# Two-layer trunk of attention, spatial gating and gated delta-rule branches

A Trainium2 kernel in Tile, and a series of changes to it. Each change is traced through the code, then its result is given.

Each of the two layers projects the normalised activations `X`, held as a high and a low fp16 part, with three products per k-block that accumulate in PSUM. `chain` yields the convolution features, gates and delta-rule recurrence of one branch, while `fill` yields the spatial-gating branch, the gate pass `c_gate` and attention; `merge` interleaves the two by credit, and `out_layer` then forms the output and the next `X`. The modulation tiles `AB` and `gg` come from the generator `mod`, of which the prologue draws four steps before `make_h` builds the first `X`. The DRAM tile `cg_d` carries the gates of `c_gate` to `c_final`, and `mix_d` carries the results of the branches to `out_layer`. The order between a read and a write of one tile comes from dependencies recorded as the code touches that tile, so a read gets a dependency only on writes that stand ahead of it in the code.

## The inputs

The reference program's inputs, by name, type and shape:

~~~text
x_prompt: float32 [1, 128, 1024]
x_sample: float32 [1, 1024, 1024]
cache_k: float32 [1, 2, 128, 2, 64]
cache_v: float32 [1, 2, 128, 2, 64]
state_delta: float32 [1, 2, 2, 4, 64, 64]
c: float32 [1, 1024]
c_ctx: float32 [1024]
w_mod: float32 [2, 1024, 3072]
b_mod: float32 [2, 3072]
g_pre: float32 [2, 1024]
w_in: float32 [2, 1024, 3088]
attn_sink: float32 [2, 8]
sgu_ln_g: float32 [2, 256]
sgu_ln_b: float32 [2, 256]
sgu_w: float32 [2, 4, 128, 128]
sgu_b: float32 [2, 4, 128]
gdn_conv_w: float32 [2, 5, 768]
gdn_a_log: float32 [2, 2, 4]
gdn_dt_bias: float32 [2, 2, 4]
gdn_norm_g: float32 [2, 64]
g_post: float32 [2, 1024]
w_out: float32 [2, 1024, 1024]
~~~

## The kernel

This version passes the check below. Parts that the changes do not touch are left out, as marked.

~~~python
import itertools
from contextlib import ExitStack, contextmanager
import numpy as np
import concourse.bass as bass
import concourse.tile as tile
from concourse import mybir
from concourse.masks import make_identity
from concourse._compat import with_exitstack
F32 = mybir.dt.float32
F16 = mybir.dt.float16
BF16 = mybir.dt.bfloat16
AF = mybir.ActivationFunctionType
ALU = mybir.AluOpType
AX = mybir.AxisListType
PSUM = bass.MemoryType.PSUM
DM = 1024
NL = 2
WS = 16.0
IWS = 1.0 / WS
EPS = 1e-6
NEG = -1e30
NT = 9
CTX = 8
C_Q, C_K, C_V, C_AG = 0, 512, 640, 768
C_BU, C_BV, C_BG = 1280, 1536, 1792
C_CQ, C_CK, C_CV, C_AB, C_CG = 2048, 2304, 2560, 2816, 2832
C_PREP, C_SOLVE, C_STEP, SCALE, BOOST = 3.5, 1.9, 1.6, (1.1, 1.0), 0
# ... lines 28 to 36 left out
):
    nc = tc.nc
    V, S_, G, T = nc.vector, nc.scalar, nc.gpsimd, nc.tensor
    dma = nc.sync.dma_start
    def bc(ap, axis, n):
        a = ap.unsqueeze(axis)
        shape = list(a.shape)
        shape[axis] = n
        return a.to_broadcast(shape)
    def pool(name, bufs=1, side=None):
        return tc.tile_pool(name=name, bufs=bufs, side=side, reuse_waits="tile")
    per = ctx.enter_context(tc.tile_pool(name="per", bufs=1))
    dr = ctx.enter_context(tc.tile_pool(name="dr", bufs=1, space=bass.MemoryType.DRAM))
    psm = ctx.enter_context(tc.tile_pool(name="psm", bufs=1, space=PSUM))
    wgp = ctx.enter_context(tc.tile_pool(name="wgp", bufs=2))
    stg = ctx.enter_context(tc.tile_pool(name="stg", bufs=2))
    vec = ctx.enter_context(tc.tile_pool(name="vec", bufs=1))
    ngen = [0]
    def nm(s):
        ngen[0] += 1
        return f"{s}_{ngen[0]}"
    def bank(tag, bufs, cols=512, dt=F32):
        return psm.tile([128, cols], dt, tag=tag, name=nm("ps"), bufs=bufs)
    def psp():
        return bank("p", 2)
    def psa(cols=512, dt=F32):
        return bank("a", 2, cols, dt)
    def psb():
        return bank("b", 1)
    def psw(cols=512, dt=F32):
        return bank("c", 1, cols, dt)
    def psv():
        return bank("v", 1)
    @contextmanager
    def filler():
        at = tc.cur_priority
        tc.cur_priority = at + 40000
        yield
        tc.cur_priority = at
    ident = per.tile([128, 128], F32, name="ident")
    make_identity(nc, ident)
    id16 = per.tile([128, 128], F16, name="id16")
    V.tensor_copy(id16, ident)
    idb = per.tile([128, 128], BF16, name="idb")
    V.tensor_copy(idb, ident)
    CK = per.tile([128, 644], F32, name="CK")
# ... lines 83 to 88 left out
    triIc16 = per.tile([128, 2, 64], F16, name="triIc16")
    mneg = per.tile([128, 2, 64], BF16, name="mneg")
    ctmp = stg.tile([128, 256], F32, tag="st", name="ctmp")
# ... lines 92 to 94 left out
    triL16 = per.tile([128, 2, 128], F16, name="triL16")
    V.tensor_copy(triL16, CK[:, 256:512].rearrange("p (r c) -> p r c", r=2))
    mhalf = per.tile([128, 16], F32, name="mhalf")
    G.memset(mhalf, -0.5)
    ones = per.tile([128, 128], F32, name="ones")
    G.memset(ones, 1.0)
    X = per.tile([128, NT, 8, 2, 128], F16, name="X")
    xs1 = dr.tile([NT * 128, DM], F32, name="xs1")
    zab_d = dr.tile([NT * 128, 16], F32, name="zab_d")
    mix_d = dr.tile([NT, 128, 8, 2, 128], F16, name="mix_d")
    cg_d = dr.tile([2, 128, NT * 128], F32, name="cg_d")
    bdt = [per.tile([128, 2, 128], F32, name=f"bd{i}") for i in range(8)]
# ... lines 107 to 109 left out
    def rsqrt(dst, src, n):
        G.tensor_tensor(dst, src, mhalf[:, 0:n], op=ALU.pow)
    def load_w(src, cols, dst=None):
        if dst is None:
            dst = wgp.tile([128, 8, 2, 256], F16, tag="wg", name=nm("wg"))
        view = src.rearrange("(k p) c -> p k c", p=128)
        for h in range(2):
            st = stg.tile([128, 4, 256], F32, tag="st", name=nm("st"))
# ... lines 118 to 124 left out
    def proj_tok(ps, t, wg, c0=0, n=256):
        i = 0
        for k in range(8):
            for (a, b) in ((0, 0), (0, 1), (1, 0)):
                T.matmul(ps, X[:, t, k, a, :], wg[:, k, b, c0:c0 + n], start=(i == 0), stop=(i == 23))
                i += 1
    def layer_vectors(l):
        rows = stg.tile([96, 128], F32, tag="st", name=nm("rows"))
        dma(rows[0:8], g_pre[l].rearrange("(a b) -> a b", b=128))
        dma(rows[8:16], g_post[l].rearrange("(a b) -> a b", b=128))
        dma(rows[16:40], b_mod[l].rearrange("(a b) -> a b", b=128))
        dma(rows[40:70], gdn_conv_w[l].rearrange("k (a b) -> (k a) b", b=128))
        dma(rows[70:74], sgu_b[l])
        dma(rows[74:75, 0:64], gdn_norm_g[l:l + 1, :])
        dma(rows[74:75, 64:128], gdn_norm_g[l:l + 1, :])
        dma(rows[75:83], c[0].rearrange("(a b) -> a b", b=128))
        dma(rows[83:91], c_ctx.rearrange("(a b) -> a b", b=128))
        ps = psw()
        T.transpose(ps[:, 0:91], rows[0:91, :], ident[0:91, 0:91])
        vt = vec.tile([128, 96], F32, tag="vt", name=nm("vt"), bufs=2)
        V.tensor_copy(vt[:, 0:91], ps[:, 0:91])
        return vt
    def mod_out():
        return (vec.tile([128, 2, 8, 2], F32, tag="AB", name=nm("AB"), bufs=2),
                vec.tile([128, 8, 2], F32, tag="gg", name=nm("gg"), bufs=2))
    def mod(l, vt, mp_, AB, gg, wmp=None):
        th = mp_.tile([128, 16], F32, tag="cth", name=nm("cth"))
        S_.activation(th, vt[:, 75:91], AF.Tanh, scale=0.5)
        ch = mp_.tile([128, 16], F32, tag="chh", name=nm("chh"))
        V.tensor_scalar(ch, vt[:, 75:91], 0.5, None, op0=ALU.mult)
        csp = mp_.tile([128, 8, 32], F32, tag="csp", name=nm("csp"))
        G.memset(csp, 0.0)
        V.scalar_tensor_tensor(csp[:, :, 0:2].transpose([0, 2, 1]), th.rearrange("p (c k) -> p c k", c=2), 1.0,
                               ch.rearrange("p (c k) -> p c k", c=2), op0=ALU.add, op1=ALU.mult)
        for part in (1, 0, 2):
            mt = mp_.tile([128, 8, 2], F32, tag="mt", name=nm("mt"), bufs=2)
            for cb in (2 * part, 2 * part + 1):
                f0 = 4 * (cb % 2)
                ps = psp()
                for k2 in range(4):
                    if wmp is not None and part < 2:
                        st = wmp.tile([128, 4, 256], F32, tag="wm", name=nm("wm"), bufs=8)
                    else:
                        st = stg.tile([128, 4, 256], F32, tag="st", name=nm("st"))
                    s = st.rearrange("p a b -> p (a b)").rearrange("p (k c) -> p k c", k=2)
                    dma(s, w_mod[l, 256 * k2:256 * k2 + 256, 512 * cb:512 * cb + 512].rearrange("(k p) c -> p k c", p=128))
                    for kk in range(2):
                        k = 2 * k2 + kk
                        j = k % 4
                        T.matmul(ps[32 * j:32 * j + 32, :], csp[:, k, :], s[:, kk, :], start=(k < 4), stop=(k >= 4))
                mp = mp_.tile([128, 512], F32, tag="mp", name=nm("mp"))
                S_.copy(mp, ps)
                pm = bank("o", 1)
                for b in range(4):
                    T.matmul(pm[:, 2 * b:2 * b + 2], mp[:, 128 * b:128 * b + 128], selc, start=True, stop=True)
                V.tensor_tensor(mt[:, f0:f0 + 4], pm[:, 0:8].rearrange("p (f c) -> p f c", c=2),
                                bc(vt[:, 16 + 8 * part + f0:20 + 8 * part + f0], 2, 2), op=ALU.add)
                if cb % 2 and part == 1:
                    V.scalar_tensor_tensor(AB[:, 0], mt, 1.0, bc(vt[:, 0:8], 2, 2), op0=ALU.add, op1=ALU.mult)
                elif cb % 2 and part == 0:
                    V.tensor_copy(AB[:, 1], mt)
                elif cb % 2:
                    V.tensor_tensor(gg, mt, bc(vt[:, 8:16], 2, 2), op=ALU.mult)
                yield 1
    def norm_x(hp, xt, xn):
        sq = hp.tile([128, DM], F32, tag="hf", name=nm("sq"))
        ss = hp.tile([128, 1], F32, tag="ss", name=nm("ss"))
        S_.activation(sq, xt, AF.Square, accum_out=ss)
        ms = hp.tile([128, 1], F32, tag="ms", name=nm("ms"))
        V.tensor_scalar(ms, ss, 1.0 / DM, EPS, op0=ALU.mult, op1=ALU.add)
        rs = hp.tile([128, 1], F32, tag="rs", name=nm("rs"))
        rsqrt(rs, ms, 1)
        S_.activation(xn, xt, AF.Copy, scale=rs)
    def make_h(hp, xn, t, AB, first=False):
        cond = 1 if t == CTX else 0
        hf = hp.tile([128, 8, 128], F32, tag="hf", name=nm("hf"))
        for hh in range(2):
# ... lines 202 to 204 left out
            for k in range(4):
                kk = 4 * hh + k
                a, b = AB[:, 0, kk, cond:cond + 1], AB[:, 1, kk, cond:cond + 1]
                if first and hh:
                    S_.activation(hf[:, kk, :], ps[:, 128 * k:128 * k + 128], AF.Identity, scale=a, bias=b)
                else:
                    V.tensor_scalar(hf[:, kk, :], ps[:, 128 * k:128 * k + 128], a, b, op0=ALU.mult, op1=ALU.add)
        S_.copy(X[:, t, :, 0, :], hf)
        (V if first and t % 2 else G).tensor_tensor(X[:, t, :, 1, :], hf, X[:, t, :, 0, :], op=ALU.subtract)
    LATP = 1028
    def c_features(l, vt, cqkv, cw):
        with pool(f"cv{l}", 2) as cv:
            for gi, col in ((0, C_CQ), (1, C_CK), (2, C_CV)):
                wg = load_w(w_in[l, :, col:col + 256], 256)
                for hg in range(2):
                    ct = 2 * gi + hg
                    zT = cv.tile([128, 1160], F32, tag="zT", name=nm("zT"))
# ... lines 222 to 234 left out
                    y = cv.tile([128, 1156], F32, tag="y", name=nm("y"))
                    S_.activation(y, zT[:, 0:1156], AF.Copy, scale=cw[:, ct:ct + 1])
                    for tap in range(1, 5):
                        V.scalar_tensor_tensor(y, zT[:, tap:tap + 1156], cw[:, tap * 6 + ct:tap * 6 + ct + 1], y,
                                               op0=ALU.mult, op1=ALU.add)
                    th = cv.tile([128, 1156], F32, tag="th", name=nm("th"), bufs=1)
                    S_.activation(th, y, AF.Tanh)
                    yP = cv.tile([128, 9, 128], F32, tag="yP", name=nm("yP"))
                    for (s0, s1, d) in ((0, 512, yP[:, 0:8, 0:64]), (512, 1024, yP[:, 7::-1, 64:128]),
                                        (LATP, LATP + 128, yP[:, 8, :])):
                        a, b = th[:, s0:s1], y[:, s0:s1]
                        if s1 - s0 == 512:
                            a, b = (z.rearrange("p (n t) -> p n t", t=64) for z in (a, b))
                        V.scalar_tensor_tensor(d, a, 1.0, b, op0=ALU.add, op1=ALU.mult)
                    yield 1.0
                    dst = cqkv[hg][gi]
                    for (p0, p1) in ((0, 4), (4, 8), (8, 9)):
# ... lines 252 to 258 left out
                        else:
                            sq = cv.tile([128, 512], F32, tag="sq", name=nm("sq"))
                            S_.activation(sq[:, 0:n * 128], ps[:, 0:n * 128], AF.Square)
                            ss = cv.tile([128, 8], F32, tag="ss", name=nm("ss"))
                            V.reduce_sum(ss[:, 0:2 * n], sq[:, 0:n * 128].rearrange("p (a d) -> p a d", d=64), axis=AX.X)
                            s1 = cv.tile([128, 8], F32, tag="s1", name=nm("s1"))
                            sc = 64.0 if gi == 0 else 1.0
                            V.tensor_scalar(s1[:, 0:2 * n], ss[:, 0:2 * n], sc, sc * EPS, op0=ALU.mult, op1=ALU.add)
                            rn = cv.tile([128, 8], F32, tag="rn", name=nm("rn"))
                            rsqrt(rn[:, 0:2 * n], s1[:, 0:2 * n], 2 * n)
                            V.tensor_tensor(o.rearrange("p (a d) -> p a d", d=64),
                                            ps[:, 0:n * 128].rearrange("p (a d) -> p a d", d=64),
                                            bc(rn[:, 0:2 * n], 2, 64), op=ALU.mult)
    def c_gates(l, cp, out):
        GB = cp.tile([128, 2, 2, 9, 4], F32, name=nm("GB"))
        with pool(f"gt{l}", 1) as gp:
            wab = gp.tile([128, 8, 2, 16], F16, name="wab")
            sab = gp.tile([128, 8, 16], F32, name="sab")
# ... lines 277 to 280 left out
            for t in range(NT):
                proj_tok(ps[:, 16 * t:16 * t + 16], t, wab, 0, 16)
            yield 4.0
            zab = gp.tile([128, NT, 16], F32, name="zab")
            S_.activation(zab, ps[:, 0:144].rearrange("p (t c) -> p t c", c=16), AF.Copy, scale=IWS)
            dtb = gp.tile([128, 8], F32, name="dtb")
            dma(dtb, gdn_dt_bias[l].rearrange("d h -> (d h)").partition_broadcast(128))
            al = gp.tile([128, 8], F32, name="al")
            dma(al, gdn_a_log[l].rearrange("d h -> (d h)").partition_broadcast(128))
            ea = gp.tile([128, 8], F32, name="ea")
            S_.activation(ea, al, AF.Exp)
            a = gp.tile([128, NT, 8], F32, name="a")
            V.tensor_tensor(a, zab[:, :, 0:8], bc(dtb, 1, NT), op=ALU.add)
            ab = gp.tile([128, NT, 8], F32, name="ab")
            S_.activation(ab, a, AF.Abs)
            ex = gp.tile([128, NT, 8], F32, name="ex")
            S_.activation(ex, ab, AF.Exp, scale=-1.0)
            ln = gp.tile([128, NT, 8], F32, name="ln")
            S_.activation(ln, ex, AF.Ln, bias=1.0)
            sp = gp.tile([128, NT, 8], F32, name="sp")
            V.scalar_tensor_tensor(sp, a, 0.0, ln, op0=ALU.max, op1=ALU.add)
            zo = gp.tile([128, NT, 16], F32, name="zo")
            V.scalar_tensor_tensor(zo[:, :, 0:8], sp, -1.0, bc(ea, 1, NT), op0=ALU.mult, op1=ALU.mult)
            tb = gp.tile([128, NT, 8], F32, name="tb")
            S_.activation(tb, zab[:, :, 8:16], AF.Tanh, scale=0.5)
            V.tensor_scalar(zo[:, :, 8:16], tb, 0.5, 0.5, op0=ALU.mult, op1=ALU.add)
            dma(zab_d.rearrange("(t p) c -> p t c", p=128), zo)
            yield 4.0
            lat = zab_d[0:1024, :].rearrange("(n i) c -> i n c", i=64)
            cx = zab_d[1024:1152, :].rearrange("(n i) c -> i n c", i=64)
            for kind in range(2):
                for r in range(2):
                    ct = kind * 8 + 4 * r
                    cb = kind * 8 + 4 * (1 - r)
                    dma(GB[0:64, kind, r, 0:8, :], lat[:, 0:8, ct:ct + 4])
                    dma(GB[64:128, kind, r, 0:8, :], lat[:, 15:7:-1, cb:cb + 4])
                    dma(GB[0:64, kind, r, 8, :], cx[:, 0, ct:ct + 4])
                    dma(GB[64:128, kind, r, 8, :], cx[:, 1, cb:cb + 4])
        ps = psw()
        for r in range(2):
# ... lines 321 to 323 left out
        eg = cp.tile([128, 3, 2, 9, 4], F32, name=nm("eg"))
        S_.activation(eg.rearrange("p a b c d -> p (a b c d)"), ps[:, 0:216], AF.Exp)
        kdf = cp.tile([128, 72], F32, name=nm("kdf"))
        V.tensor_tensor(kdf, GB[:, 1].rearrange("p a b c -> p (a b c)"), eg[:, 1].rearrange("p a b c -> p (a b c)"), op=ALU.mult)
        egm = cp.tile([128, 72, 2], F32, name=nm("egm"))
        V.tensor_tensor(egm, bc(eg[:, 0].rearrange("p a b c -> p (a b c)"), 2, 2), bc(mtb, 1, 72), op=ALU.mult)
        kdm = cp.tile([128, 72, 2], F32, name=nm("kdm"))
        V.tensor_tensor(kdm, bc(kdf, 2, 2), bc(mtb, 1, 72), op=ALU.mult)
        gh = cp.tile([128, 72], F16, name=nm("gh"))
        gl = cp.tile([128, 72], F16, name=nm("gl"))
# ... lines 334 to 336 left out
        out.extend((GB, eg, egm, kdm, gh, gl))
        yield 6.0
    def unit(r, p):
        return (16 + r) if p == CTX else 8 * r + p
    def solve(hp, MY):
# ... lines 342 to 344 left out
        for m in range(31, 0, -1):
            for i, (M, Y) in enumerate(MY):
                m3 = M.rearrange("p (r c) -> p r c", c=32)
                y3 = Y.rearrange("p (r c) -> p r c", c=32)
                tmp = hp.tile([128, 256], F32, tag=f"tmp{i}", name=nm("tmp"), bufs=1)
# ... lines 350 to 353 left out
                V.tensor_tensor(y3[:, 0:m, m:32], y3[:, 0:m, m:32], t3, op=ALU.subtract)
            yield C_SOLVE
    def gdn(l, hg, qkv, gates, oacc, ng):
        GB, eg, egm, kdm, gh, gl = gates
        Cq, Ck, Cv = qkv
        h0 = 2 * hg
        def gi(r, p):
            return (r * 9 + p) * 4 + h0
        with pool(f"gd{l}{hg}", 1) as hp:
            NA = hp.tile([128, 2, 18, 2, 64], F32, name=nm("NA"))
            xp = {}
            with pool(f"ge{l}{hg}", 2) as ep:
                order = [CTX] + list(range(8))
                for p in order:
                    PK = ep.tile([128, 4, 2, 128], F16, tag="PK", name=nm("PK"))
# ... lines 369 to 382 left out
                    PT = ep.tile([128, 4, 2, 128], F16, tag="PT", name=nm("PT"), bufs=1)
# ... lines 384 to 389 left out
                    for r in range(2):
# ... lines 391 to 393 left out
                        gt = ep.tile([128, 2, 2, 64], F16, tag="gt", name=nm("gt"))
                        G.tensor_tensor(gt[:, 0], bc(triIc16[:, r, :], 1, 2), bc(ghr, 2, 64), op=ALU.mult)
                        G.tensor_tensor(gt[:, 1], bc(triIc16[:, r, :], 1, 2), bc(glr, 2, 64), op=ALU.mult)
                        xps = psv()
                        xo = xps[:, 0:128].rearrange("p (h c) -> p h c", h=2)
                        T.matmul(xo, triL16[:, r, :], gt[:, 0], start=True, stop=False)
                        T.matmul(xo, triL16[:, r, :], gt[:, 1], start=False, stop=False)
                        T.matmul(xo, idb, bc(mneg[:, r, :], 1, 2), start=False, stop=True)
                        E = ep.tile([128, 2, 64], F32, tag="E", name=nm("E"))
                        S_.activation(E, xo, AF.Exp)
                        be = GB[:, 1].rearrange("p a b c -> p (a b c)")[:, gi(r, p):gi(r, p) + 2]
                        G.tensor_tensor(E, E, bc(be, 2, 64), op=ALU.mult)
                        k4 = kkq.rearrange("p (h k c) -> p h k c", h=2, k=2)
                        for hb in (0, 64):
                            V.tensor_tensor(NA[hb:hb + 64, :, u, :, :].transpose([0, 2, 1, 3]),
                                            k4[hb:hb + 64, :, :, hb:hb + 64],
                                            bc(E[hb:hb + 64], 2, 2), op=ALU.mult)
                    yield C_PREP
                MY = []
                for (bt, us, nl) in ((0, ((0, 0, 8), (1, 8, 8)), 32), (1, ((0, 16, 1), (1, 17, 1)), 4)):
                    D = ep.tile([128, nl, 32], F32, tag=("b4", "d4")[bt], name=nm("D"), bufs=(4, 1)[bt])
# ... lines 415 to 425 left out
                    M = ep.tile([128, 1024], F32, tag="b4", name=nm("M"), bufs=4)
# ... lines 427 to 432 left out
                    Y = ep.tile([128, 1024], F32, tag="b4", name=nm("Y"), bufs=4)
# ... lines 434 to 436 left out
                for (bt, nl) in ((0, 32), (1, 4)):
                    Y = MY[bt][1]
                    PQ = []
                    for f in range(2):
                        if bt == 0 and f == 0:
                            P_ = hp.tile([128, 32, 32], F32, name=nm("XP"))
                        else:
                            P_ = ep.tile([128, 32, 32], F32, tag="b4", name=nm("XQ"), bufs=4)
# ... lines 445 to 447 left out
                    XP = PQ[0] if bt == 0 else hp.tile([128, 4, 32], F32, name=nm("XPs"))
# ... lines 449 to 456 left out
            with pool(f"gs{l}{hg}", 2) as sp, pool(f"cf{l}{hg}", 2) as fp:
                def step(r, p, S, idx):
                    u = unit(r, p)
                    bt, lane = (1, 2 * r) if p == CTX else (0, 2 * u)
                    X_ = xp[bt]
# ... lines 462 to 471 left out
                    R = sp.tile([128, 2, 128], F32, tag="R", name=nm("R"))
# ... lines 473 to 481 left out
                    Ys = sp.tile([128, 2, 128], F32, tag="Ys", name=nm("Ys"))
# ... lines 483 to 486 left out
                    R2 = sp.tile([128, 2, 64], F32, tag="R2", name=nm("R2"))
# ... lines 488 to 495 left out
                    nw = sp.tile([128, 2, 128], F32, tag="nw", name=nm("nw"))
                    S_.activation(nw, wps[:, 0:256].rearrange("p (h c) -> p h c", h=2), AF.Copy, scale=-1.0)
                    qg = sp.tile([128, 2, 2, 64], F32, tag="qg", name=nm("qg"))
# ... lines 499 to 501 left out
                    qT = sp.tile([128, 2, 128], F32, tag="qT", name=nm("qT"))
                    S_.copy(qT, qps[:, 0:256].rearrange("p (h c) -> p h c", h=2))
                    kd = sp.tile([128, 2, 2, 64], F32, tag="kd", name=nm("kd"))
# ... lines 505 to 510 left out
                    vn = sp.tile([128, 2, 64], F32, tag="vn", name=nm("vn"))
# ... lines 512 to 518 left out
                    Sd = sp.tile([128, 2, 64], F32, tag="Sd", name=nm("Sd"))
                    G.tensor_tensor(Sd, S, bc(eg[:, 2, r, p, h0:h0 + 2], 2, 64), op=ALU.mult)
                    Sn = sp.tile([128, 2, 64], F32, tag="S", name=nm("S"), bufs=4)
# ... lines 522 to 528 left out
                def swap(S):
                    Sn = sp.tile([128, 2, 64], F32, tag="S", name=nm("Sx"), bufs=4)
                    dma(Sn[0:64], S[64:128])
                    dma(Sn[64:128], S[0:64])
                    return Sn
                Sl = sp.tile([128, 2, 64], F32, tag="S", name=nm("S0"), bufs=4)
                for d in range(2):
                    dma(Sl[64 * d:64 * d + 64], state_delta[0, l, d, h0:h0 + 2].rearrange("h d v -> d h v"))
                Sc = sp.tile([128, 2, 64], F32, tag="S", name=nm("Sc"), bufs=4)
# ... lines 538 to 562 left out
    def c_gate(l, cgp):
        wg = load_w(w_in[l, :, C_CG:C_CG + 256], 256)
        for kt in range(2):
            for (t0, t1) in ((0, 4), (4, 8), (8, 9)):
                n = (t1 - t0) * 128
                ps = psp()
                i = 0
                for k in range(8):
                    for (a, b) in ((0, 0), (1, 0), (0, 1)):
                        T.matmul(ps[:, 0:n], wg[:, k, b, 128 * kt:128 * kt + 128], X[:, t0:t1, k, a, :],
                                 start=(i == 0), stop=(i == 23))
                        i += 1
                th = cgp.tile([128, 512], F32, tag="th", name=nm("th"), bufs=2)
                S_.activation(th[:, 0:n], ps[:, 0:n], AF.Tanh, scale=IWS * 0.5)
                V.scalar_tensor_tensor(th[:, 0:n], th[:, 0:n], 1.0, ps[:, 0:n], op0=ALU.add, op1=ALU.mult)
                dma(cg_d[kt, :, 128 * t0:128 * t1], th[:, 0:n])
                yield n / 512 * 5.2
    def c_final(l, fp, ng, oacc, p):
        o = oacc[:, p, :]
        sq = fp.tile([128, 256], F32, tag="sq", name=nm("sq"))
        S_.activation(sq, o, AF.Square)
        ss = fp.tile([128, 4], F32, tag="ss", name=nm("ss"))
        V.reduce_sum(ss, sq.rearrange("p (h d) -> p h d", d=64), axis=AX.X)
        ms = fp.tile([128, 4], F32, tag="ms", name=nm("ms"))
        V.tensor_scalar(ms, ss, 1.0 / 64, EPS, op0=ALU.mult, op1=ALU.add)
        rn = fp.tile([128, 4], F32, tag="rn", name=nm("rn"))
        rsqrt(rn, ms, 4)
        on = fp.tile([128, 256], F32, tag="on", name=nm("on"))
        V.tensor_tensor(on.rearrange("p (h d) -> p h d", d=64), o.rearrange("p (h d) -> p h d", d=64),
                        bc(rn, 2, 64), op=ALU.mult)
        cg = fp.tile([128, 2, 2, 64], F32, tag="cg", name=nm("cg"))
# ... lines 594 to 599 left out
        of = fp.tile([128, 2, 2, 64], F32, tag="of", name=nm("of"))
        V.scalar_tensor_tensor(of.rearrange("p k n t -> p (k n t)"), ps[:, 0:256], ng,
                               cg.rearrange("p k n t -> p (k n t)"), op0=ALU.mult, op1=ALU.mult)
        oc = fp.tile([128, 2, 2, 2, 64], F16, tag="oc", name=nm("oc"))
# ... lines 604 to 608 left out
    def b_branch(l, vt, bp):
        wsT = bp.tile([128, 4, 2, 128], F16, tag="wsT", name=nm("wsT"), bufs=1)
        wsf = bp.tile([128, 512], F32, tag="xc", name=nm("wsf")).rearrange("p (g s) -> p g s", g=4)
# ... lines 612 to 618 left out
        lng = bp.tile([128, 256], F32, tag="lng", name=nm("lng"), bufs=1)
        lnb = bp.tile([128, 256], F32, tag="lnb", name=nm("lnb"), bufs=1)
        dma(lng, sgu_ln_g[l].partition_broadcast(128))
        dma(lnb, sgu_ln_b[l].partition_broadcast(128))
        bs = bp.tile([128, 2, 4], F32, tag="bs", name=nm("bs"), bufs=1)
# ... lines 624 to 626 left out
        for ts in pairs:
# ... lines 628 to 632 left out
            sm = bp.tile([128, 8], F32, tag="sm", name=nm("sm"))
            V.reduce_sum(sm[:, 0:4 * n], x8, axis=AX.X)
            mu = bp.tile([128, 8], F32, tag="mu", name=nm("mu"))
            V.tensor_scalar(mu[:, 0:4 * n], sm[:, 0:4 * n], 1.0 / 64, None, op0=ALU.mult)
            xc = bp.tile([128, 512], F32, tag="xc", name=nm("xc"))
            c8 = xc[:, 0:256 * n].rearrange("p (a d) -> p a d", d=64)
            V.tensor_tensor(c8, x8, bc(mu[:, 0:4 * n], 2, 64), op=ALU.subtract)
            sq = bp.tile([128, 512], F32, tag="sq", name=nm("sq"), bufs=1)
            S_.activation(sq[:, 0:256 * n], xc[:, 0:256 * n], AF.Square, scale=IWS)
            ss = bp.tile([128, 8], F32, tag="ss", name=nm("ss"))
            V.reduce_sum(ss[:, 0:4 * n], sq[:, 0:256 * n].rearrange("p (a d) -> p a d", d=64), axis=AX.X)
            ms = bp.tile([128, 8], F32, tag="ms", name=nm("ms"))
            V.tensor_scalar(ms[:, 0:4 * n], ss[:, 0:4 * n], 1.0 / 64, EPS, op0=ALU.mult, op1=ALU.add)
            r = bp.tile([128, 8], F32, tag="r", name=nm("r"))
            rsqrt(r[:, 0:4 * n], ms[:, 0:4 * n], 4 * n)
            r2 = bp.tile([128, 8], F32, tag="r2", name=nm("r2"))
# ... lines 649 to 653 left out
            vg = bp.tile([128, 2, 512], F16, tag="vg", name=nm("vg"))
# ... lines 655 to 663 left out
            M = bp.tile([128, 512], F32, tag="ob", name=nm("M"), bufs=5)
# ... lines 665 to 678 left out
        for i, ts in enumerate(pairs):
# ... lines 680 to 683 left out
            th = bp.tile([128, 512], F32, tag="xc", name=nm("th"))
# ... lines 685 to 690 left out
            ot = bp.tile([128, 2, 2, 2, 128], F16, tag="ot", name=nm("OTB"))
# ... lines 692 to 698 left out
    def rope_tile(rp, src, nh, rt):
        n = nh * 64
        a = rp.tile([128, 256], F32, tag="ra", name=nm("ra"), bufs=1)
        u = rp.tile([128, 256], F32, tag="ru", name=nm("ru"), bufs=1)
        s3 = src.rearrange("p (h d) -> p h d", d=64)
        V.tensor_tensor(a[:, 0:n].rearrange("p (h d) -> p h d", d=64), s3, bc(rt[:, 0:64], 1, nh), op=ALU.mult)
        V.tensor_tensor(u[:, 0:n].rearrange("p (h d) -> p h d", d=64), s3, bc(rt[:, 64:128], 1, nh), op=ALU.mult)
        a4 = a[:, 0:n].rearrange("p (g s f) -> p g s f", s=2, f=16)
        u4 = u[:, 0:n].rearrange("p (g s f) -> p g s f", s=2, f=16)
        V.tensor_tensor(a4[:, :, 0, :], a4[:, :, 0, :], u4[:, :, 1, :], op=ALU.add)
        V.tensor_tensor(a4[:, :, 1, :], a4[:, :, 1, :], u4[:, :, 0, :], op=ALU.add)
        return a
    def attention(l, other=iter(())):
        with pool(f"t3{l}", 1, "right") as p1, pool(f"t3b{l}", 2, "right") as p2:
            Kh = p1.tile([128, 2, 1280], F16, name="Kh")
            Kl = p1.tile([128, 2, 1280], F16, name="Kl")
            Vt = p1.tile([128, 10, 2, 2, 64], F16, name="Vt")
            am = p1.tile([128, 896], F32, name="am")
            dma(am, amask)
            sk = p1.tile([128, 8], F32, name="sk")
            dma(sk, attn_sink[l].partition_broadcast(128))
            nsk = p1.tile([128, 8], F32, name="nsk")
            V.tensor_scalar(nsk, sk, -1.0, None, op0=ALU.mult)
            def put_k(kf, pos):
                kt = p2.tile([128, 2, 2, 2, 64], F16, tag="ql", name=nm("kt"), bufs=1)
# ... lines 724 to 735 left out
            def put_v(vf, pos):
                v3 = vf.rearrange("p (h d) -> p h d", d=64)
                S_.copy(Vt[:, pos, :, 0, :], v3)
                G.tensor_tensor(Vt[:, pos, :, 1, :], v3, Vt[:, pos, :, 0, :], op=ALU.subtract)
            ckv = p2.tile([128, 256], F32, tag="ga", name=nm("ckv"))
# ... lines 741 to 747 left out
            for t in ordert:
                ps = psp()
                proj_tok(ps[:, 0:256], t, wkv)
                rt = p2.tile([128, 128], F32, tag="rt", name=nm("rt"))
                dma(rt, rope[t])
                ka = rope_tile(p2, ps[:, 0:128], 2, rt)
                vf = p2.tile([128, 256], F32, tag="ga", name=nm("vf"))[:, 0:128]
# ... lines 755 to 758 left out
                if t == CTX:
                    dma(new_k[0, l].rearrange("t h d -> t (h d)"), ka[:, 0:128])
                    dma(new_v[0, l].rearrange("t h d -> t (h d)"), vf)
                yield 2.9
            def prep(kv, t, wq, wa):
                pq = psp()
                proj_tok(pq[:, 0:256], t, wq)
                proj_tok(pq[:, 256:512], t, wa)
                rt = p2.tile([128, 128], F32, tag="rt", name=nm("rt"))
                dma(rt, rope[t])
                qa = rope_tile(p2, pq[:, 0:256], 4, rt)
                th = p2.tile([128, 256], F32, tag="ga", name=nm("ga"))
                S_.activation(th, pq[:, 256:512], AF.Tanh, scale=IWS * 0.5)
                V.scalar_tensor_tensor(th, th, 1.0, pq[:, 256:512], op0=ALU.add, op1=ALU.mult)
                ql = p2.tile([128, 4, 2, 64], F16, tag="ql", name=nm("ql"), bufs=1)
                q3 = qa.rearrange("p (h d) -> p h d", d=64)
# ... lines 775 to 779 left out
                qT = p2.tile([128, 4, 128], F16, tag="qT", name=nm("qT"))
                S_.copy(qT.rearrange("p h c -> p (h c)"), pst)
                return qT, th
            def heads(kv, t, qT, th):
# ... lines 784 to 792 left out
                mx = p2.tile([128, 4], F32, tag="mx", name=nm("mx"))
                sm = p2.tile([128, 4], F32, tag="sm", name=nm("sm"))
                nmx = p2.tile([128, 4], F32, tag="nmx", name=nm("nmx"))
                pops = bank("o", 1)[:, 0:256]
                for h in range(4):
# ... lines 798 to 806 left out
                    sS = p2.tile([128, 512], F32, tag="sS", name=nm("sS"))
                    V.tensor_tensor_reduce(sS[:, 0:nk], ps[:, 0:nk], mk, 1.0, NEG, ALU.add, ALU.max,
                                           accum_out=mx[:, h:h + 1])
                    V.scalar_tensor_tensor(nmx[:, h:h + 1], mx[:, h:h + 1], -0.125, nsk[:, hh:hh + 1],
# ... lines 811 to 816 left out
                    PT = p2.tile([128, 2, 512], F16, tag="PT", name=nm("PT"))
# ... lines 818 to 820 left out
                    for j, b in enumerate(blist):
                        for (a, v) in ((0, 0), (0, 1), (1, 0)):
                            T.matmul(pops[:, 64 * h:64 * h + 64], PT[:, a, 128 * j:128 * j + 128], Vt[:, b, kv, v, :],
                                     start=(i == 0), stop=(i == n - 1))
                            i += 1
                    yield 1.3
                es = p2.tile([128, 4], F32, tag="es", name=nm("es"))
                V.tensor_tensor(es, sk[:, skv], nmx, op=ALU.add)
                S_.activation(es, es, AF.Exp)
                den = p2.tile([128, 4], F32, tag="den", name=nm("den"))
                V.tensor_tensor(den, sm, es, op=ALU.add)
                V.tensor_scalar(den, den, 2.0 * WS, None, op0=ALU.mult)
                rd = p2.tile([128, 4], F32, tag="rd", name=nm("rd"))
                V.reciprocal(rd, den)
                G.tensor_tensor(th.rearrange("p (h d) -> p h d", d=64), th.rearrange("p (h d) -> p h d", d=64),
                                bc(rd, 2, 64), op=ALU.mult)
                oa = p2.tile([128, 256], F32, tag="oa", name=nm("oa"), bufs=1)
                V.tensor_tensor(oa, pops, th, op=ALU.mult)
# ... lines 839 to 841 left out
                OTA = p2.tile([128, 2, 2, 128], F16, tag="OTA", name=nm("OTA"), bufs=1)
# ... lines 843 to 849 left out
            for i in range(len(seq) + 1):
                if i < len(seq):
# ... lines 852 to 855 left out
                    ready.append((kv, t, *prep(kv, t, *wts[kv])))
                    yield 5.4
                if i > 0:
                    yield from heads(*ready.pop(0))
                    if next(other, None) is not None:
                        yield 3.5
    def out_layer(l, gg, nextAB):
        last = l == NL - 1
        with pool(f"o1{l}", 1, "right") as p1, pool(f"o2{l}", 2, "right") as p2:
            wo = []
            for i in range(4):
                w = p1.tile([128, 8, 2, 256], F16, name=nm("wo"))
                wo.append(load_w(w_out[l, :, 256 * i:256 * i + 256], 256, w))
            GG = {}
            for ti, t in enumerate((3, 4, 2, 5, 1, 6, 0, 7, 8)):
                cond = 1 if t == CTX else 0
                if cond not in GG:
                    g = p1.tile([128, DM], F32, tag="GG", name=nm("GG"))
                    for hh in range(2):
                        ps = psa()
                        for k in range(4):
                            kk = 4 * hh + k
                            dg = p2.tile([128, 128], F32, tag="dg", name=nm("dg"))
                            V.tensor_scalar(dg, ident, gg[:, kk, cond:cond + 1], None, op0=ALU.mult)
                            T.matmul(ps[:, 128 * k:128 * k + 128], ones, dg, start=True, stop=True)
                        S_.copy(g[:, 512 * hh:512 * hh + 512], ps)
                    GG[cond] = g
                OTm = p2.tile([128, 8, 2, 128], F16, tag="OTm", name=nm("OTm"))
                dma(OTm, mix_d[t])
                xt = p2.tile([128, DM], F32, tag="xt", name=nm("xt"))
                src = (x_prompt[0] if t == CTX else x_sample[0, 128 * t:128 * t + 128]) if l == 0 \
                    else xs1[128 * t:128 * t + 128]
                dma(xt, src)
                mix = []
                s2 = p2.tile([128, 2], F32, tag="s2", name=nm("s2"))
                for hh in range(2):
                    ps = psp() if ti % 2 == 0 else (psw() if hh else psb())
                    for i in range(2):
                        w = wo[2 * hh + i]
                        n = 0
                        for k in (0, 1, 2, 3, 4, 5, 6, 7):
                            for (a, b) in ((0, 0), (0, 1), (1, 0)):
                                T.matmul(ps[:, 256 * i:256 * i + 256], OTm[:, k, a, :], w[:, k, b, :], start=(n == 0), stop=(n == 23))
                                n += 1
                    sq = p2.tile([128, 512], F32, tag="sq", name=nm("sq"))
                    S_.activation(sq, ps, AF.Square, scale=IWS, accum_out=s2[:, hh:hh + 1])
                    mix.append(ps)
                ms = p2.tile([128, 1], F32, tag="ms2", name=nm("ms2"))
                V.tensor_tensor(ms, s2[:, 0:1], s2[:, 1:2], op=ALU.add)
                V.tensor_scalar(ms, ms, 1.0 / DM, EPS, op0=ALU.mult, op1=ALU.add)
                rs = p2.tile([128, 1], F32, tag="rs2", name=nm("rs2"))
                rsqrt(rs, ms, 1)
                V.tensor_scalar(rs, rs, IWS, None, op0=ALU.mult)
                for hh in range(2):
                    sl = slice(512 * hh, 512 * hh + 512)
                    tm = p2.tile([128, 512], F32, tag="sq", name=nm("tm"))
                    V.scalar_tensor_tensor(tm, mix[hh], rs, GG[cond][:, sl], op0=ALU.mult, op1=ALU.mult)
                    G.tensor_tensor(xt[:, sl], xt[:, sl], tm, op=ALU.add)
                if last:
                    dma(y_prompt[0] if t == CTX else y_sample[0, 128 * t:128 * t + 128], xt)
                else:
                    dma(xs1[128 * t:128 * t + 128], xt)
                    xn = p2.tile([128, DM], F32, tag="xn", name=nm("xn"), bufs=1)
                    norm_x(p2, xt, xn)
                    make_h(p2, xn, t, nextAB)
    mp0 = ctx.enter_context(tc.tile_pool(name="mod0", bufs=1))
    vt = layer_vectors(0)
    AB, gg = mod_out()
    with pool("pro", 2, "right") as pro, pool("wm", 1, "right") as wmp:
        mod0 = mod(0, vt, mp0, AB, gg, wmp)
        for _ in range(4):
            next(mod0)
        xts = []
        for t in range(NT):
            xt = pro.tile([128, DM], F32, name=nm("xt"), bufs=1)
# ... lines 931 to 933 left out
        for t in range(NT):
            make_h(pro, xts[t], t, AB, True)
    def merge(chain, fill, scale):
        credit = 0.0
        while True:
            at = tc.cur_priority
            tc.cur_priority = max(at - BOOST, 0)
            got = next(chain, None)
            tc.cur_priority = at + tc.cur_priority - max(at - BOOST, 0)
            if got is None:
                break
            credit += got * scale
            while credit > 0:
                c_ = next(fill, None)
                if c_ is None:
                    credit = -1e9
                else:
                    credit -= c_
        for _ in fill:
            pass
    for l in range(NL):
        ls = ExitStack()
        cp = ctx.enter_context(ls).enter_context(pool(f"cs{l}", 1))
        cw = cp.tile([128, 30], F32, name=nm("cw"))
        V.tensor_scalar(cw, vt[:, 40:70], IWS * 0.5, None, op0=ALU.mult)
        ng = cp.tile([128, 1], F32, name=nm("ng"))
        V.tensor_scalar(ng, vt[:, 74:75], IWS * 0.5, None, op0=ALU.mult)
        oacc = cp.tile([128, 9, 256], F32, name=nm("oacc"))
        cqkv = [[cp.tile([128, 9, 128], F32, name=nm("cqkv")) for _ in range(3)] for _ in range(2)]
        nxt = [None, None, None]
        def chain():
            gates = []
            yield from c_features(l, vt, cqkv, cw)
            yield from c_gates(l, cp, gates)
            for hg in range(2):
                yield from gdn(l, hg, cqkv[hg], gates, oacc, ng)
        def fill():
            with pool(f"bp{l}", 2, "right") as bp:
                yield from b_branch(l, vt, bp)
            with pool(f"cg{l}", 1, "right") as cgp:
                yield from c_gate(l, cgp)
            if l + 1 < NL:
                with pool(f"mod{l + 1}", 1, "right") as mp_:
                    nxt[0] = layer_vectors(l + 1)
                    nxt[1:] = mod_out()
                    yield from attention(l, itertools.chain(mod0, mod(l + 1, nxt[0], mp_, nxt[1], nxt[2])))
            else:
                yield from attention(l)
        merge(chain(), fill(), SCALE[l])
        out_layer(l, gg, nxt[1])
        ls.close()
        vt, AB, gg = nxt
def _constants():
    f = np.float32
# ... lines 988 to 1025 left out
_INS = ["x_prompt", "x_sample", "cache_k", "cache_v", "state_delta", "c", "c_ctx", "w_mod", "b_mod", "g_pre", "w_in",
        "attn_sink", "sgu_ln_g", "sgu_ln_b", "sgu_w", "sgu_b", "gdn_conv_w", "gdn_a_log", "gdn_dt_bias",
        "gdn_norm_g", "g_post", "w_out"]
_OUTS = [((1, 128, 1024), "float32"), ((1, 1024, 1024), "float32"), ((1, 2, 128, 2, 64), "float32"),
         ((1, 2, 128, 2, 64), "float32"), ((1, 2, 2, 4, 64, 64), "float32")]
def kernel(**inputs):
    import concourse.bacc as _bacc
    from concourse.bass_utils import run_bass_kernel_spmd as _run
    nc = _bacc.Bacc("TRN2", target_bir_lowering=False, num_devices=1)
    arrays, args = {}, []
    named = [(n, inputs[n]) for n in _INS] + list(zip(("rope", "cst", "amask"), _constants()))
    for name, a in named:
        a = np.ascontiguousarray(a)
        arrays[f"in_{name}_dram"] = a
        args.append(nc.dram_tensor(f"in_{name}_dram", a.shape, mybir.dt.from_np(a.dtype), kind="ExternalInput").ap())
    for i, (shape, dtype) in enumerate(_OUTS):
        args.append(nc.dram_tensor(f"out_{i}_dram", shape, mybir.dt.from_np(np.dtype(dtype)), kind="ExternalOutput").ap())
    with tile.TileContext(nc) as tc:
        hybrid_trunk(tc, *args)
    r = _run(nc, [arrays], core_ids=[0])
    return tuple(r.results[0][f"out_{i}_dram"] for i in range(len(_OUTS)))
~~~

## The check

Each version is built for the chip and then run in the instruction-level simulator with its race detector on. The run must end, and the outputs must be finite and agree with the reference within bounds. A version can fail by a data race (a PSUM bank conflict among them), a semaphore race, a deadlock, NaN or inf, wrong values, a read of memory that it has not written, or a refusal by the build. The simulator fills memory that was never written with NaN and refuses most reads of bytes that still belong to an earlier tile. Tile gives a tile its slot at its first write; tiles of one tag take their slots in the order in which the code first writes them, while other ready work may be reordered; a deadlock over slots is found when the kernel is built.

## Change 1, to the kernel above

This one passes the check and is taken as given; some later changes start from it.

~~~diff
--- before.py
+++ after.py
@@ -24,6 +24,7 @@
 C_Q, C_K, C_V, C_AG = 0, 512, 640, 768
 C_BU, C_BV, C_BG = 1280, 1536, 1792
 C_CQ, C_CK, C_CV, C_AB, C_CG = 2048, 2304, 2560, 2816, 2832
+DBG = {}
 C_PREP, C_SOLVE, C_STEP, SCALE, BOOST = 3.5, 1.9, 1.6, (1.1, 1.0), 0
 @with_exitstack
 def hybrid_trunk(
@@ -73,6 +74,9 @@
         tc.cur_priority = at + 40000
         yield
         tc.cur_priority = at
+    def dbg(key, ap):
+        if key in DBG:
+            dma(DBG[key], ap)
     ident = per.tile([128, 128], F32, name="ident")
     make_identity(nc, ident)
     id16 = per.tile([128, 128], F16, name="id16")
~~~

## Change 2, on top of change 1

~~~diff
--- before.py
+++ after.py
@@ -25,7 +25,7 @@
 C_BU, C_BV, C_BG = 1280, 1536, 1792
 C_CQ, C_CK, C_CV, C_AB, C_CG = 2048, 2304, 2560, 2816, 2832
 DBG = {}
-C_PREP, C_SOLVE, C_STEP, SCALE, BOOST = 3.5, 1.9, 1.6, (1.1, 1.0), 0
+C_PREP, C_SOLVE, C_STEP, SCALE, BOOST = 3.5, 1.9, 1.6, (1.1, 1.1), 0
 @with_exitstack
 def hybrid_trunk(
     ctx: ExitStack,
@@ -183,13 +183,13 @@
                     T.matmul(pm[:, 2 * b:2 * b + 2], mp[:, 128 * b:128 * b + 128], selc, start=True, stop=True)
                 V.tensor_tensor(mt[:, f0:f0 + 4], pm[:, 0:8].rearrange("p (f c) -> p f c", c=2),
                                 bc(vt[:, 16 + 8 * part + f0:20 + 8 * part + f0], 2, 2), op=ALU.add)
-                if cb % 2 and part == 1:
-                    V.scalar_tensor_tensor(AB[:, 0], mt, 1.0, bc(vt[:, 0:8], 2, 2), op0=ALU.add, op1=ALU.mult)
-                elif cb % 2 and part == 0:
-                    V.tensor_copy(AB[:, 1], mt)
-                elif cb % 2:
-                    V.tensor_tensor(gg, mt, bc(vt[:, 8:16], 2, 2), op=ALU.mult)
                 yield 1
+            if part == 1:
+                V.scalar_tensor_tensor(AB[:, 0], mt, 1.0, bc(vt[:, 0:8], 2, 2), op0=ALU.add, op1=ALU.mult)
+            elif part == 0:
+                V.tensor_copy(AB[:, 1], mt)
+            else:
+                V.tensor_tensor(gg, mt, bc(vt[:, 8:16], 2, 2), op=ALU.mult)
     def norm_x(hp, xt, xn):
         sq = hp.tile([128, DM], F32, tag="hf", name=nm("sq"))
         ss = hp.tile([128, 1], F32, tag="ss", name=nm("ss"))
@@ -983,6 +983,8 @@
                     yield from attention(l, itertools.chain(mod0, mod(l + 1, nxt[0], mp_, nxt[1], nxt[2])))
             else:
                 yield from attention(l)
+            with pool(f"cg{l}", 1, "right") as cgp:
+                yield from c_gate(l, cgp)
         merge(chain(), fill(), SCALE[l])
         out_layer(l, gg, nxt[1])
         ls.close()
~~~

The change sets the second `SCALE` entry to 1.1, moves the writes of `AB` and `gg` in `mod` behind each part's last `yield`, and adds a second `c_gate` pass after attention. Two things are to be checked: whether a repeated write of `cg_d` is ordered with and agrees with what `c_final` reads, and whether four `next(mod0)` calls write all of `AB` before `make_h` reads it.

The first `c_gate` pass keeps its place ahead of `attention`, and with a larger `SCALE[1]` `merge` has drawn no less from `fill` by the end of any chain step. The second pass multiplies the same `w_in` columns by the same `X` in the same 24 products, because `make_h`, which writes `X`, is called in the prologue and in `out_layer`, both outside `merge`. Its six stores repeat equal values, and edges on the tile `cg_d` order them behind loads already traced. This place holds.

`part` runs over (1, 0, 2) with two `cb` each, and `yield 1` stands inside the `cb` loop. Call 1 stops at `cb` 2 and call 2 at 3. Call 3 writes `AB[:, 0]` and stops at `cb` 0; call 4 stops at `cb` 1. `V.tensor_copy(AB[:, 1], mt)` now needs a fifth call, which is `next(other, None)` in `attention`.

Before that, `make_h(pro, xts[t], t, AB, True)` takes `AB[:, 1, kk, cond:cond + 1]` as an operand. The read stands ahead of the write, so no edge delays it, and it meets unwritten bytes.

Verdict: it reads memory that it has not written, or goes out of bounds.

Result: the version read memory that it had not written, or went out of bounds.

~~~text
RuntimeError: Attempt to read data for sbuf tensor AB_4_133 (id: 27) accessed memory that's uninitialized
~~~

## Change 3, on top of change 1

This one passes the check and is taken as given; a later change starts from it.

~~~diff
--- before.py
+++ after.py
@@ -25,7 +25,7 @@
 C_BU, C_BV, C_BG = 1280, 1536, 1792
 C_CQ, C_CK, C_CV, C_AB, C_CG = 2048, 2304, 2560, 2816, 2832
 DBG = {}
-C_PREP, C_SOLVE, C_STEP, SCALE, BOOST = 3.5, 1.9, 1.6, (1.1, 1.0), 0
+C_PREP, C_SOLVE, C_STEP, SCALE, BOOST = 3.5, 1.9, 1.6, (1.1, 1.1), 0
 @with_exitstack
 def hybrid_trunk(
     ctx: ExitStack,
~~~

## Change 4, to the kernel above

~~~diff
--- before.py
+++ after.py
@@ -24,7 +24,8 @@
 C_Q, C_K, C_V, C_AG = 0, 512, 640, 768
 C_BU, C_BV, C_BG = 1280, 1536, 1792
 C_CQ, C_CK, C_CV, C_AB, C_CG = 2048, 2304, 2560, 2816, 2832
-C_PREP, C_SOLVE, C_STEP, SCALE, BOOST = 3.5, 1.9, 1.6, (1.1, 1.0), 0
+DBG = {}
+C_PREP, C_SOLVE, C_STEP, SCALE, BOOST = 3.5, 1.9, 1.6, (1.1, 1.1), 0
 @with_exitstack
 def hybrid_trunk(
     ctx: ExitStack,
@@ -179,13 +180,13 @@
                     T.matmul(pm[:, 2 * b:2 * b + 2], mp[:, 128 * b:128 * b + 128], selc, start=True, stop=True)
                 V.tensor_tensor(mt[:, f0:f0 + 4], pm[:, 0:8].rearrange("p (f c) -> p f c", c=2),
                                 bc(vt[:, 16 + 8 * part + f0:20 + 8 * part + f0], 2, 2), op=ALU.add)
-                if cb % 2 and part == 1:
-                    V.scalar_tensor_tensor(AB[:, 0], mt, 1.0, bc(vt[:, 0:8], 2, 2), op0=ALU.add, op1=ALU.mult)
-                elif cb % 2 and part == 0:
-                    V.tensor_copy(AB[:, 1], mt)
-                elif cb % 2:
-                    V.tensor_tensor(gg, mt, bc(vt[:, 8:16], 2, 2), op=ALU.mult)
                 yield 1
+            if part == 1:
+                V.scalar_tensor_tensor(AB[:, 0], mt, 1.0, bc(vt[:, 0:8], 2, 2), op0=ALU.add, op1=ALU.mult)
+            elif part == 0:
+                V.tensor_copy(AB[:, 1], mt)
+            else:
+                V.tensor_tensor(gg, mt, bc(vt[:, 8:16], 2, 2), op=ALU.mult)
     def norm_x(hp, xt, xn):
         sq = hp.tile([128, DM], F32, tag="hf", name=nm("sq"))
         ss = hp.tile([128, 1], F32, tag="ss", name=nm("ss"))
@@ -970,8 +971,6 @@
         def fill():
             with pool(f"bp{l}", 2, "right") as bp:
                 yield from b_branch(l, vt, bp)
-            with pool(f"cg{l}", 1, "right") as cgp:
-                yield from c_gate(l, cgp)
             if l + 1 < NL:
                 with pool(f"mod{l + 1}", 1, "right") as mp_:
                     nxt[0] = layer_vectors(l + 1)
@@ -979,6 +978,8 @@
                     yield from attention(l, itertools.chain(mod0, mod(l + 1, nxt[0], mp_, nxt[1], nxt[2])))
             else:
                 yield from attention(l)
+            with pool(f"cg{l}", 1, "right") as cgp:
+                yield from c_gate(l, cgp)
         merge(chain(), fill(), SCALE[l])
         out_layer(l, gg, nxt[1])
         ls.close()
~~~

The change adds an empty `DBG`, sets the second `SCALE` entry to 1.1, moves the writes of `AB` and `gg` in `mod` behind each part's last `yield`, and moves `c_gate` after attention. Two things are to be checked: whether `AB[:, 1]` is written before the first `make_h` reads it, and whether `c_gate` writes each part of `cg_d` before `c_final` reads it.

`AB` has shape `[128, 2, 8, 2]`, and `make_h` takes its scale from `AB[:, 0, kk, cond:cond + 1]` and its bias from `AB[:, 1, kk, cond:cond + 1]`. The prologue calls `next(mod0)` four times. With `part` in the order (1, 0, 2), the calls stop at the `yield 1` of `cb` 2, 3, 0 and 1. The third call passes the end of part 1 and writes `AB[:, 0]`. The fourth halts inside part 0's loop, one step short of `V.tensor_copy(AB[:, 1], mt)`.

The fifth call is `next(other, None)` in `attention`, whereas `make_h(pro, xts[t], t, AB, True)` runs in the prologue. Its read of `AB[:, 1]` has no earlier write to wait for and finds 16 floats per partition that were never written.

`c_gate` now starts only when `attention` is exhausted. The credit in `merge` alone stands between its stores and the `c_final` loads, and a load traced ahead of its store gets no edge to it. All of `merge` follows the prologue in code order and so in priority; the read of `AB` is met first.

Verdict: it reads memory that it has not written, or goes out of bounds.

Result: the version read memory that it had not written, or went out of bounds.

~~~text
RuntimeError: Attempt to read data for sbuf tensor AB_4_133 (id: 27) accessed memory that's uninitialized
~~~

## Change 5, on top of change 3

~~~diff
--- before.py
+++ after.py
@@ -183,13 +183,13 @@
                     T.matmul(pm[:, 2 * b:2 * b + 2], mp[:, 128 * b:128 * b + 128], selc, start=True, stop=True)
                 V.tensor_tensor(mt[:, f0:f0 + 4], pm[:, 0:8].rearrange("p (f c) -> p f c", c=2),
                                 bc(vt[:, 16 + 8 * part + f0:20 + 8 * part + f0], 2, 2), op=ALU.add)
-                if cb % 2 and part == 1:
-                    V.scalar_tensor_tensor(AB[:, 0], mt, 1.0, bc(vt[:, 0:8], 2, 2), op0=ALU.add, op1=ALU.mult)
-                elif cb % 2 and part == 0:
-                    V.tensor_copy(AB[:, 1], mt)
-                elif cb % 2:
-                    V.tensor_tensor(gg, mt, bc(vt[:, 8:16], 2, 2), op=ALU.mult)
                 yield 1
+            if part == 1:
+                V.scalar_tensor_tensor(AB[:, 0], mt, 1.0, bc(vt[:, 0:8], 2, 2), op0=ALU.add, op1=ALU.mult)
+            elif part == 0:
+                V.tensor_copy(AB[:, 1], mt)
+            else:
+                V.tensor_tensor(gg, mt, bc(vt[:, 8:16], 2, 2), op=ALU.mult)
     def norm_x(hp, xt, xn):
         sq = hp.tile([128, DM], F32, tag="hf", name=nm("sq"))
         ss = hp.tile([128, 1], F32, tag="ss", name=nm("ss"))
@@ -974,8 +974,6 @@
         def fill():
             with pool(f"bp{l}", 2, "right") as bp:
                 yield from b_branch(l, vt, bp)
-            with pool(f"cg{l}", 1, "right") as cgp:
-                yield from c_gate(l, cgp)
             if l + 1 < NL:
                 with pool(f"mod{l + 1}", 1, "right") as mp_:
                     nxt[0] = layer_vectors(l + 1)
~~~

The change moves the writes of `AB` and `gg` in `mod` behind each part's last `yield` and removes the `c_gate` pass from `fill`. Two things are to be checked: whether `cg_d` is written in each layer before `c_final` loads it, and whether the four `next(mod0)` calls of the prologue reach the writes of both halves of `AB` that `make_h` reads.

`cg_d` is filled by the six stores of `c_gate`, two `kt` times three token ranges, and `fill` called it once per layer. The diff drops that call, so `fill` goes from `b_branch` to `attention` and the stores vanish. `c_final` still loads `cg_d`, which is then memory never written. That is one fault, and it lies in `chain`, which `merge` drives only after the prologue.

In `mod`, `part` takes 1, 0, 2 and each part has two `cb`, with `yield 1` inside the `cb` loop. The four prologue calls stop at `cb` 2, 3, 0 and 1. Call 3 runs past part 1's loop and writes `AB[:, 0]`. The write of the other half, `V.tensor_copy(AB[:, 1], mt)`, stands behind the yield at which call 4 halts.

The prologue then runs `make_h(pro, xts[t], t, AB, True)`, whose operand `b` is `AB[:, 1, kk, cond:cond + 1]`. The fifth call stands in `attention`, so nothing holds the read back. It touches unwritten bytes of `AB`, ahead of `c_final` in code order and in priority.

Verdict: it reads memory that it has not written, or goes out of bounds.

Result: the version read memory that it had not written, or went out of bounds.

~~~text
RuntimeError: Attempt to read data for sbuf tensor AB_4_133 (id: 27) accessed memory that's uninitialized
~~~
